# A change to a kernel

A Trainium2 kernel in raw Bass. Each change is traced through the code before it is run; then its result is given, and at the end why.

## The inputs

From the reference program:

~~~python
D_MODEL = 1024
BATCH = 1
SEQ = 512
DEPTH = 1
N_META = 16
ATT_HEADS = 8
ATT_HEAD_DIM = D_MODEL // 16
ATT_WIDTH = ATT_HEADS * ATT_HEAD_DIM
KV_LATENT = D_MODEL // 8
IDX_HEADS = 4
IDX_DIM = D_MODEL // 16
TOPK_MAX = 256
Q_BLOCK = 128
ML_HEADS = 4
ML_V_DIM = D_MODEL // 8
ML_QK_DIM = ML_V_DIM // 2
ML_WIDTH = ML_HEADS * ML_V_DIM
ML_CHUNK = 64
CONV_WIDTH = 4
GATE_SOFTCAP = 15.0
M_INIT = -1e30
D_FF = ((8 * D_MODEL // 3 + 255) // 256) * 256
LN_EPS = 1e-5
IN_SIZES = (ATT_WIDTH, KV_LATENT, IDX_HEADS * IDX_DIM, IDX_DIM, IDX_HEADS,
            2 * ML_HEADS * ML_QK_DIM, ML_WIDTH, ML_WIDTH, ML_HEADS, ML_HEADS)
D_IN = sum(IN_SIZES)
kernel_name = "hymba_dsa_mlstm_macaron_deepnorm"
_drawn_inputs = setup_inputs
def setup_inputs(seed: int = 0) -> dict:
    key = jax.random.key(seed)
    ks = jax.random.split(key, 24)
    beta = (8 * DEPTH) ** -0.25
    f32 = jnp.float32
    def nrm(k, shape, scale):
        return jax.random.normal(k, shape, f32) * scale
    return {
        "x": nrm(ks[0], (BATCH, SEQ, D_MODEL), 1.0),
        "meta_tokens": nrm(ks[1], (N_META, D_MODEL), 1.0),
        "ln1_g": 1.0 + nrm(ks[2], (DEPTH, D_MODEL), 0.02),
        "ln1_b": nrm(ks[3], (DEPTH, D_MODEL), 0.02),
        "ffn1_w_gate": nrm(ks[4], (DEPTH, D_MODEL, D_FF), D_MODEL ** -0.5),
        "ffn1_w_up": nrm(ks[5], (DEPTH, D_MODEL, D_FF), D_MODEL ** -0.5),
        "ffn1_w_down": nrm(ks[6], (DEPTH, D_FF, D_MODEL), D_FF ** -0.5 * beta),
        "w_in": nrm(ks[7], (DEPTH, D_MODEL, D_IN), D_MODEL ** -0.5),
        "w_uk": nrm(ks[8], (DEPTH, ATT_HEADS, ATT_HEAD_DIM, KV_LATENT), ATT_HEAD_DIM ** -0.5),
        "w_uv": nrm(ks[9], (DEPTH, ATT_HEADS, KV_LATENT, ATT_HEAD_DIM), KV_LATENT ** -0.5),
        "kv_norm_g": 1.0 + nrm(ks[10], (DEPTH, KV_LATENT), 0.02),
        "conv_w": nrm(ks[11], (DEPTH, CONV_WIDTH, 2 * ML_HEADS * ML_QK_DIM), CONV_WIDTH ** -0.5),
        "b_igate": nrm(ks[12], (DEPTH, ML_HEADS), 0.1),
        "b_fgate": jnp.linspace(3.0, 6.0, ML_HEADS, dtype=f32)[None, :] + nrm(ks[13], (DEPTH, ML_HEADS), 0.1),
        "ml_norm_g": 1.0 + nrm(ks[14], (DEPTH, ML_WIDTH), 0.02),
        "w_out": nrm(ks[15], (DEPTH, D_MODEL, D_MODEL), D_MODEL ** -0.5 * beta),
        "ln2_g": 1.0 + nrm(ks[16], (DEPTH, D_MODEL), 0.02),
        "ln2_b": nrm(ks[17], (DEPTH, D_MODEL), 0.02),
        "ffn2_w_gate": nrm(ks[18], (DEPTH, D_MODEL, D_FF), D_MODEL ** -0.5),
        "ffn2_w_up": nrm(ks[19], (DEPTH, D_MODEL, D_FF), D_MODEL ** -0.5),
        "ffn2_w_down": nrm(ks[20], (DEPTH, D_FF, D_MODEL), D_FF ** -0.5 * beta),
        "ln3_g": 1.0 + nrm(ks[21], (DEPTH, D_MODEL), 0.02),
        "ln3_b": nrm(ks[22], (DEPTH, D_MODEL), 0.02),
    }
def setup_inputs(seed=0):
    import zlib
    import numpy as np
    out = dict(_drawn_inputs(seed))
    spreads = {}
    factors = {'kv_norm_g': 8.0,
     'b_igate': 64.0,
     'ml_norm_g': 44.838,
     'ln2_g': 2.832,
     'ln2_b': 2.835,
     'ln3_g': 7.568,
     'ln3_b': 7.78}
    for name, (base, spread) in spreads.items():
        noise = np.random.default_rng([zlib.crc32(name.encode()), seed]).standard_normal(out[name].shape)
        drawn = base * np.exp(spread * noise) if base else spread * noise
        out[name] = __import__('jax').numpy.asarray(drawn.astype(out[name].dtype))
    for name, factor in factors.items():
        out[name] = (out[name] * factor).astype(out[name].dtype)
    return out
~~~

## The kernel

This version passes the check below. Parts that the changes do not touch are left out, as marked.

~~~python
from contextlib import ExitStack
import numpy as np
import concourse.bass as bass
from concourse import mybir
F32 = mybir.dt.float32
F32R = mybir.dt.float32r
ALU = mybir.AluOpType
ACT = mybir.ActivationFunctionType
AX = mybir.AxisListType
P = 128
D = 1024
KT = D // P
N_META = 16
SEQ = 512
T = N_META + SEQ
# ... lines 16 to 29 left out
START = [0] + [N_META + P * j for j in range(4)]
ROWS = [N_META] + [P] * 4
NT = len(START)
END = [s + r for s, r in zip(START, ROWS)]
# ... lines 34 to 36 left out
UW = 2048
HALF_W = UW // 2
HALF_FT = FT // 2
DOWN_W = HALF_FT * P
FFN_UNITS = FT + 2 * KT
MIX_UNITS = 14
UNIT0 = {0: 0, 2: FFN_UNITS + MIX_UNITS}
MIX0 = FFN_UNITS
N_PROJ = 10
LATE_UNITS = {1: 12, 3: 13, 5: 14}
GROUPS = 2 * (NT - 1)
VW = ML_DV + 2
V_G = [0, 16]
V_B = [8, 24]
# ... lines 51 to 56 stand in the diff
def build(nc, a, out):
    ctx = ExitStack()
    with ctx:
        def sb(name, shape, dt=F32, scope=ctx):
            return scope.enter_context(nc.sbuf_tensor(name, shape, dt))
        def sem(name):
            return ctx.enter_context(nc.semaphore(name))
        ps = ctx.enter_context(nc.psum_tensor("ps", [P, 8, 512], F32))
# ... lines 65 to 67 left out
        wraw = sb("wraw", [P, 2, UW])
        whi = sb("whi", [P, 2, UW], F32R)
        wlo = sb("wlo", [P, 2, UW], F32R)
        sil = sb("sil", [P, 2, T])
# ... lines 72 to 76 left out
        zsum, ssum = ht[:, 0, :], ht[:, 1, :]
        def cols(v, p):
            return halves(v) if p == 0 else v[:, N_META:T]
        def flat(v, p):
            return v if p == 0 else v[:, N_META:T]
        def bank(b, p):
            return pair(b) if p == 0 else ps[:, b, :]
# ... lines 84 to 87 left out
        def halves(v):
            return v.rearrange("p (b n) -> p b n", b=2)
        split_scope = ExitStack()
        xh = sb("xh", [P, KT, T], F32R, split_scope)
        xl = sb("xl", [P, KT, T], F32R, split_scope)
# ... lines 93 to 97 left out
        with ExitStack() as s:
# ... lines 99 to 102 left out
            cs = sb("cs", [P, NT, 256], F32, s)
# ... lines 104 to 131 left out
        bst3 = sil[:, 0, 0:4 * KT * 6].rearrange("p (j n) -> p j n", j=4)
        mv3 = sil[:, 0, 192:200].rearrange("p (j n) -> p j n", j=4)
        sd3, rstd3 = sil[:, 0, 200:204], sil[:, 0, 204:208]
        SC_OFF = [None] + [sum(END[1:j]) for j in range(1, NT)]
# ... lines 136 to 148 left out
        kw = sil[:, :, :].rearrange("p e t -> p (e t)")[:, 0:1024].rearrange("p (i f) -> p i f", i=4)
        e_arg, k_arg = sil[0:4, 0, :], sil[0:4, 1, :]
# ... lines 151 to 161 left out
        cmat = cs[:, :, 0:LAT]
# ... lines 163 to 176 left out
        w_lo = sem("w_lo")
        w_used = sem("w_used")
        F = []
        for p in range(3):
            names = ["gate_done", "silu_done", "mul_done", "hh_done", "hl_done"] if p != 1 else []
            names += ["z_done"]
            if p != 2:
                names += ["sq_done", "sums_done", "zsum_done", "stats_done", "mu2_done", "var_done", "varc_done",
                          "sd_done", "rstd_done", "sub_done", "norm_done", "hi_done", "aff_done", "split_done"]
            F.append({n: sem(f"{n}{p}") for n in names})
        half_done = sem("half_done")
        proj_evac = sem("proj_evac")
# ... lines 189 to 271 left out
        def filled(eng, use):
            if use % 2 == 0:
                eng.wait_ge(half_done, use // 2 + 1)
            else:
                eng.wait_ge(w_used, MIX0 + use // 2 + 1)
        def keys(r, n, b):
            return ps[0:r, b, 0:n] if n <= 512 else ps[0:r, b:b + 2, 0:n // 2]
        def like_keys(v, n):
            return v if n <= 512 else halves(v)
        def kview(w):
            return w[0].rearrange("(k p) n -> p k n", p=P)
        def slot3(t, s, n):
            return t[:, s, 0:(UW // n if n != P else UW // P) * n].rearrange("p (k n) -> p k n", n=n)
        @block.sync
        def _(sp):
# ... lines 287 to 292 left out
            def slot_free(u, first):
                if not first:
                    sp.wait_ge(w_lo, u - 1)
            def load_gate_up(p, s, f, u, first=False):
                slot_free(u, first)
                g, v = kview(a[f"ffn{p // 2 + 1}_w_gate"]), kview(a[f"ffn{p // 2 + 1}_w_up"])
                dst = wraw[:, s, :].rearrange("p (m k n) -> p m k n", m=2, n=P)
                if first and s == 0:
                    load_inputs(0)
                    sp.dma_start(dst[:, 0], g[:, :, bass.ts(f, P)]).then_inc(gate0_in, 16)
                    for k0 in (0, 4):
                        sp.dma_start(dst[:, 1, k0:k0 + 4], v[:, k0:k0 + 4, bass.ts(f, P)]).then_inc(raw_in[s], 16)
                    return
                sp.dma_start(dst[:, 0], g[:, :, bass.ts(f, P)]).then_inc(raw_in[s], 16)
                sp.dma_start(dst[:, 1], v[:, :, bass.ts(f, P)]).then_inc(raw_in[s], 16)
            def load_down(p, half, m, u):
                slot_free(u, False)
                w = kview(a[f"ffn{p // 2 + 1}_w_down"])
                dst = wraw[:, half, 0:DOWN_W].rearrange("p (k n) -> p k n", n=P)
# ... lines 312 to 314 left out
            def ffn(p):
                u0 = UNIT0[p]
# ... lines 317 to 322 left out
                with sp.Fori(1, FT // 2) as i:
                    for s in range(2):
                        load_gate_up(p, s, 2 * i + s, 2 * i + (u0 + s))
                for half in range(2):
                    load_down(p, half, 0, u0 + FT + half)
                if p == 2:
                    sp.wait_ge(w_used, u0 + FT)
                    sp.dma_start(gb[:, 0, :], a["ln3_g"].broadcast_to([P, D])).then_inc(gb_in, 16)
                    sp.dma_start(gb[:, 1, :], a["ln3_b"].broadcast_to([P, D])).then_inc(gb_in, 16)
                with sp.Fori(1, KT) as m:
                    for half in range(2):
                        load_down(p, half, m, 2 * m + (u0 + FT + half))
            def mixer():
                for n in range(MIX_UNITS):
                    u = MIX0 + n
                    s = u % 2
                    slot_free(u, False)
                    dst = slot3(wraw, s, 256)
                    if n == 1:
                        sp.dma_start(dst[:, :, 0:LAT], w_in[:, :, C_CKV:C_CKV + LAT]).then_inc(raw_in[s], 16)
                        sp.dma_start(dst[:, :, LAT:S_IF], w_in[:, :, C_KI:C_KI + S_IF - LAT]).then_inc(raw_in[s], 16)
                        sp.dma_start(dst[:, :, S_IF:256], w_in[:, :, C_IF:C_IF + 8]).then_inc(raw_in[s], 16)
# ... lines 345 to 347 left out
                    if n < N_PROJ:
                        c0 = {0: C_QI, 2: C_QA, 3: C_QA + 256, 4: C_QK, 5: C_QK + 256, 6: C_V, 7: C_V + 256,
                              8: C_O, 9: C_O + 256}[n]
                        src = w_in[:, :, c0:c0 + 256]
                    else:
                        src = w_out[:, :, (n - N_PROJ) * 256:(n - N_PROJ + 1) * 256]
                    for k0 in (0, 4):
                        sp.dma_start(dst[:, k0:k0 + 4, :], src[:, k0:k0 + 4, :]).then_inc(raw_in[s], 16)
            def load_mixer_params():
                sp.wait_ge(w_used, FFN_UNITS)
# ... lines 358 to 381 left out
        def _(pool):
# ... lines 383 to 392 left out
            def x_lo(k, hi_sem, n, done, p):
                pool.wait_ge(hi_sem, n)
                pool.tensor_tensor(flat(xl[:, k, :], p), flat(x[:, k, :], p), flat(xh[:, k, :], p).bitcast(F32), ALU.subtract)\
                    .then_inc(done, 1)
            def sums(p):
                s = F[p]
# ... lines 399 to 404 left out
                pool.memset(zsum, 0.0).then_inc(s["sums_done"], 1)
                pool.memset(ssum, 0.0).then_inc(s["sums_done"], 1)
                pool.wait_ge(s["sums_done"], 2)
                zs, ss = flat(zsum, p), flat(ssum, p)
                def add(m, sq_slot, n):
                    pool.wait_ge(s["z_done"], n)
                    pool.tensor_tensor(zs, zs, flat(x[:, m, :], p), ALU.add).then_inc(s["zsum_done"], 1)
                    pool.wait_ge(s["sq_done"], n)
                    pool.tensor_tensor(ss, ss, flat(sil[:, sq_slot, :], p), ALU.add).then_inc(s["sums_done"], 1)
# ... lines 414 to 423 left out
            def norm_lo(p):
                for k in range(KT):
                    x_lo(k, F[p]["aff_done"], k + 1, F[p]["split_done"], p)
            def mix_lo(n):
                u = MIX0 + n
                pool.wait_ge(w_hi, u + 1)
                pool.tensor_tensor(wlo[:, u % 2, :], wraw[:, u % 2, :], whi[:, u % 2, :].bitcast(F32), ALU.subtract)\
                    .then_inc(w_lo, 1)
            def mixer():
                pool.wait_ge(w_used, FFN_UNITS)
# ... lines 434 to 449 left out
                pool.wait_ge(w_lo, MIX0 + 2)
                mix_lo(2)
                mix_lo(3)
                for j in range(1, NT):
                    pool.wait_ge(acc_done, 4 * j)
                    d = sc[:, SC_OFF[j] + START[j]:SC_OFF[j] + END[j]]
                    pool.affine_select(out=d, in_=d, compare_op=ALU.is_ge, fill=-MASKED if j == 1 else MASKED, base=0,
                                       pattern=[[-1, P]], channel_multiplier=1).then_inc(idx_masked, 1)
                def causal_mask(j):
                    pool.wait_ge(bias_ready, j)
                    d = sc[:, SC_OFF[j] + START[j]:SC_OFF[j] + END[j]]
# ... lines 461 to 481 left out
                for h in range(ML_H):
                    pool.wait_ge(yml_hi, h + 1)
                    pool.tensor_tensor(xl[:, 4 + h, N_META:T], yml(h), xh[:, 4 + h, N_META:T].bitcast(F32),
                                       ALU.subtract)\
# ... lines 486 to 494 left out
            for i, q in enumerate(POOL_HALVES):
# ... lines 496 to 500 left out
        def _(act):
# ... lines 502 to 506 left out
            def hi(u, s, width, late, first=False):
                act.wait_ge(raw_in[s], landed(u, s, late))
                if not first:
                    act.wait_ge(w_used, u - 1)
                act.activation(whi[:, s, 0:width], wraw[:, s, 0:width], ACT.Copy).then_inc(w_hi, 1)
            def input_hi():
                for k in range(KT):
                    if k == 1:
                        act.wait_ge(gate0_in, 16)
                        act.activation(whi[:, 0, 0:HALF_W], wraw[:, 0, 0:HALF_W], ACT.Copy).then_inc(gate0_hi, 1)
                    if k == KT // 2:
                        act.wait_ge(raw_in[0], 32)
                        act.activation(whi[:, 0, HALF_W:UW], wraw[:, 0, HALF_W:UW], ACT.Copy).then_inc(w_hi, 1)
                    if k == KT - 2:
                        hi(1, 1, UW, False, first=True)
                    act.wait_ge(x_copied, k + 1)
                    act.activation(xh[:, k, :], x[:, k, :], ACT.Copy).then_inc(xin_hi, 1)
            def ffn(p):
                s, u0, late = F[p], UNIT0[p], p > 0
                def hidden(f, e, first):
                    act.wait_ge(s["gate_done"], f + 1)
                    if not first:
                        act.wait_ge(s["mul_done"], f - 1)
                    act.activation(cols(sil[:, e, :], p), bank(4 * e, p), ACT.Silu).then_inc(s["silu_done"], 1)
                    act.wait_ge(s["mul_done"], f + 1)
                    act.activation(flat(hh[:, f, :], p), flat(ht[:, e, :], p), ACT.Copy).then_inc(s["hh_done"], 1)
                hidden(0, 0, True)
                hi(u0 + 2, 0, UW, late)
                hidden(1, 1, True)
                with act.Fori(1, FT // 2 - 1) as i:
                    for e in range(2):
                        hi(2 * i + (u0 + 1 + e), 1 - e, UW, late)
                        hidden(2 * i + e, e, False)
                hi(u0 + FT - 1, 1, UW, late)
                hidden(FT - 2, 0, False)
                hi(u0 + FT, 0, DOWN_W, late)
                hidden(FT - 1, 1, False)
                hi(u0 + FT + 1, 1, DOWN_W, late)
                hi(u0 + FT + 2, 0, DOWN_W, late)
                with act.Fori(0, KT // 2 - 1) as i:
                    for e in range(2):
# ... lines 548 to 550 left out
                        hi(2 * m + (u0 + FT + 3), 1, DOWN_W, late)
                        hi(2 * m + (u0 + FT + 4), 0, DOWN_W, late)
# ... lines 553 to 556 left out
                hi(u0 + FT + 15, 1, DOWN_W, late)
                if p == 0:
                    hi(MIX0, 0, UW, late)
                    square(p, KT - 1, 1)
                    hi(MIX0 + 1, 1, UW, True)
# ... lines 562 to 564 left out
            def copy_rows(m, e):
                act.wait_ge(z_turned, m + 1)
                act.activation(zrow[:, :, bass.ts(m, P)], ps[:, 4 + e, :].rearrange("p (j c) -> p j c", j=4), ACT.Copy)\
                    .then_inc(z_copied, 1)
            def square(p, m, e):
                s = F[p]
                act.wait_ge(s["z_done"], m + 1)
                act.wait_ge(s["sums_done"], m + 1)
                act.activation(flat(sil[:, e, :], p), flat(x[:, m, :], p), ACT.Square).then_inc(s["sq_done"], 1)
# ... lines 574 to 580 stand in the diff
                    act.wait_ge(s["norm_done"], k + 1)
                    if k == 0:
                        act.wait_ge(vec_ready, 1)
                    g, b = vec[:, V_G[p] + k:V_G[p] + k + 1], vec[:, V_B[p] + k:V_B[p] + k + 1]
                    xk = flat(x[:, k, :], p)
                    act.activation(flat(xh[:, k, :], p), xk, ACT.Identity, bias=b, scale=g).then_inc(s["hi_done"], 1)
                    act.activation(xk, xk, ACT.Identity, bias=b, scale=g).then_inc(s["aff_done"], 1)
            def proj_out(n, src, dst, func=ACT.Copy):
                filled(act, n)
                act.activation(dst, src, func).then_inc(proj_evac, 1)
            def mixer():
                for c in range(2):
                    proj_out(c, ps[:, 2 * c, :], qi[:, c, N_META:T])
# ... lines 594 to 602 stand in the diff
                for c in range(2):
                    act.wait_ge(ki_turned, c + 1)
                    r = slice(64 * c, 64 * c + 64)
                    act.activation(kit[r, 0:END[3]], ps[r, 4 + 2 * c, 0:END[3]], ACT.Copy)
                    act.activation(kit[r, END[3]:T], ps[r, 5 + 2 * c, 0:P], ACT.Copy).then_inc(ki_ready, 1)
                proj_out(4, ps[:, 0, :], qa[:, 0, N_META:T])
                for k in range(4 * (NT - 1)):
# ... lines 610 to 613 left out
                    src = keys(ROWS[j], END[j], 4 + 2 * (k % 2))
                    dst = like_keys(sil[0:ROWS[j], k % 2, 0:END[j]], END[j])
                    act.activation(dst, src, ACT.Relu).then_inc(relu_done, 1)
# ... lines 617 to 622 left out
                act.activation(ct[:, 0:END[3]], ps[:, 4, 0:END[3]], ACT.Copy)
                act.activation(ct[:, END[3]:T], ps[:, 5, 0:P], ACT.Copy).then_inc(ct_ready, 1)
                hi(MIX0 + 4, 0, UW, False)
                for c in range(2):
                    proj_out(6 + c, ps[:, 2 * c, :], qa[:, 2 + c, N_META:T])
                hi(MIX0 + 5, 1, UW, True)
                act.wait_ge(pad_ready, 1)
                def qk_out(n):
                    for c in range(2):
                        proj_out(2 * n + c, pair(2 * c), halves(up[:, 2 * (n - 4) + c, CONV - 1:CONV - 1 + T]))
                    hi(MIX0 + n + 2, n % 2, UW, True)
                def v_out(n, part):
# ... lines 635 to 638 left out
                    else:
                        proj_out(2 * n + 1, ps[:, 2, 0:256].rearrange("p (h v) -> p h v", h=2),
                                 v1[:, 4, h0:h0 + 2, 0:ML_DV])
                        hi(MIX0 + n + 2, n % 2, UW, True)
# ... lines 643 to 650 left out
                def copy_num(j):
                    for c, b in ((0, 4), (1, 7)):
                        act.wait_ge(num_done, 2 * (j - 1) + c + 1)
                        act.activation(nums[:, c::2, j - 1, :], ps[:, b, 0:2 * VW].rearrange("p (h v) -> p h v", h=2),
                                       ACT.Copy).then_inc(num_copied, 1)
# ... lines 656 to 658 left out
                act.activation(tok[:, :, 0:4], tt[:, :, 0:4], ACT.Copy)
# ... lines 660 to 677 left out
                hi(MIX0 + 10, 0, UW, True)
# ... lines 679 to 683 left out
                hi(MIX0 + 11, 1, UW, True)
                copy_num(4)
                for h in range(ATT_H):
# ... lines 687 to 690 left out
                    act.activation(ql[:, h, N_META:T], ps[:, 4 + h % 4, :], ACT.Copy).then_inc(ql_ready, 1)
                attention()
                for m in range(KT):
                    square(1, m, m % 2)
                    if m in LATE_UNITS:
                        hi(MIX0 + LATE_UNITS[m], LATE_UNITS[m] % 2, UW, True)
                hi(UNIT0[2] + 1, 1, UW, True)
            def mlstm_hi(h):
                act.wait_ge(yml_ready, h + 1)
                act.activation(xh[:, 4 + h, N_META:T], yml(h), ACT.Copy).then_inc(yml_hi, 1)
            def attention():
                def exps(G, qs):
                    j, g = 1 + G // 2, G % 2
                    n = END[j]
                    for q in qs:
# ... lines 706 to 712 left out
                        act.activation(pbuf[G % 2][:, q, 0:n], sil[:, k % 2, 0:n], ACT.Exp,
                                       bias=nmax[:, j, h:h + 1], scale=ATT_SCALE,
                                       accum_out=rsum[:, j, h:h + 1]).then_inc(p_ready, 1)
                def copy_odd(G, tiles):
                    for i in tiles:
                        t = TP0[G] + i
                        if t % 2 == 1:
# ... lines 720 to 722 left out
                            act.activation(pt_flat[0:ROWS[i], 512:1024], ps[0:ROWS[i], 1, :], ACT.Copy)\
                                .then_inc(pt_odd, 1)
                late = None
                for G in range(GROUPS + 1):
# ... lines 727 to 735 left out
                    if G >= 1:
# ... lines 737 to 741 left out
                        act.activation(olt[g], ps[:, 3, :], ACT.Copy).then_inc(ol_ready, 1)
# ... lines 743 to 748 left out
            def att_hi(j):
                act.wait_ge(yt_turned, j)
                act.activation(xh[:, 0:4, START[j]:END[j]], ps[:, 2, :].rearrange("p (c r) -> p c r", c=4),
                               ACT.Copy).then_inc(ya_hi, 1)
# ... lines 753 to 760 left out
            for i, q in enumerate(POOL_HALVES):
                act.wait_ge(centred, q + 1)
                act.activation(half_row(zrow, q), half_row(zrow, q), ACT.Copy, scale=rstd3[:, q // 2:q // 2 + 1])\
                    .then_inc(scaled, 1)
        @block.tensor
        def _(pe):
            def split_product(s, col, k, b, first, last, data, p=0, passes=(0, 1, 2)):
                w_h, w_l = whi[:, s, col:col + P], wlo[:, s, col:col + P]
                a_h, a_l = data
                for n, (w, v) in enumerate(((w_h, a_h), (w_l, a_h), (w_h, a_l))):
                    if n in passes:
                        for e, width, mov in moving(v[:, k, :], p):
                            mm = pe.matmul(ps[:, b + e, 0:width], w, mov, start=(first and n == 0), stop=(last and n == 2))
                return mm
            X = (xh, xl)
            def turn(k):
# ... lines 777 to 779 left out
                if k % 4 == 0:
                    pe.wait_ge(rows_in[k // 4], 16 * 2)
                for j in range(NT):
                    dst = ps[:, b, START[j]:END[j]] if j < 4 else ps[:, b + 1, 0:P]
                    tp = pe.transpose(dst, xin[0:ROWS[j], j, k * P:(k + 1) * P], ident[0:ROWS[j], 0:ROWS[j]])
                tp.then_inc(x_turned, 1)
# ... lines 786 to 799 stand in the diff
                    for k in range(4):
                        turn(k)
                    pe.wait_ge(gate0_lo, 1)
                    first_unit(range(4), (0,))
                    pe.wait_ge(w_lo, 1)
                    first_unit((0, 1), (1,))
                    turn(4)
                    first_unit((2,), (1,))
                    turn(5)
                    first_unit((3,), (1,))
                    turn(6)
                    first_unit((4,), (0, 1))
                    turn(7)
                    first_unit((5, 6, 7), (0, 1))
# ... lines 814 to 820 stand in the diff
                        pe.wait_ge(s["mul_done"], f - 1)
                    for m in range(2):
# ... lines 823 to 829 stand in the diff
                def down(m, b, u):
                    for half in range(2):
                        pe.wait_ge(w_lo, u + (half + 1))
                        for k in range(HALF_FT):
                            kk = half * HALF_FT + k
                            if isinstance(m, int) and m == 0 and kk == FT - 1:
                                pe.wait_ge(s["hl_done"], FT)
                            mm = split_product(half, k * P, kk, b, kk == 0, kk == FT - 1, (hh, hl), p)
                        mm.then_inc(w_used, 1)
                        if p == 2 and half == 0 and not (isinstance(m, int) and m == 0):
                            turn_z(m - 1, 5 - b // 2, m)
                def turn_z(m, b, n):
                    pe.wait_ge(s["z_done"], n)
                    if not (isinstance(m, int) and m == 0):
                        pe.wait_ge(z_copied, m)
                    for j in range(4):
                        mm = pe.transpose(ps[:, b, j * P:(j + 1) * P], ht[:, b - 4, START[j + 1]:END[j + 1]], ident[:, :])
# ... lines 847 to 849 left out
                for m in range(2):
                    down(m, 2 * m, u0 + FT + 2 * m)
# ... lines 852 to 854 left out
                with pe.Fori(1, KT // 2) as i:
                    for e in range(2):
                        pe.wait_ge(s["z_done"], 2 * i + (e - 1))
                        down(2 * i + e, 2 * e, 4 * i + (u0 + FT + 2 * e))
                if p == 2:
                    turn_z(KT - 1, 5, KT)
            def keep_warm(n):
                for _ in range(n):
                    pe.matmul(ps[:, 0, 0:P], mean_w[:, :], mean_w[:, :], start=True, stop=True)
            def stats(p):
                s = F[p]
# ... lines 866 to 875 stand in the diff
                    mm.then_inc(s["stats_done"], 1)
            def by_feature(n, use, mc, p=0):
                u = MIX0 + n
                for k in range(KT):
                    mm = split_product(u % 2, k * 256 + mc * P, k, 2 * (use % 2), k == 0, k == KT - 1, X, p)
                mm.then_inc(w_used if use % 2 else half_done, 1)
            def by_token(dst, j, w_h, w_l):
                for k in range(KT):
                    t0 = START[j]
                    v_h, v_l = xh[:, k, t0:t0 + P], xl[:, k, t0:t0 + P]
                    for n, (v, w) in enumerate(((v_h, w_h(k)), (v_l, w_h(k)), (v_h, w_l(k)))):
                        mm = pe.matmul(dst, v, w, start=(k == 0 and n == 0), stop=(k == KT - 1 and n == 2))
                return mm
            def bank_pair_free(use):
                if use >= 2:
                    pe.wait_ge(proj_evac, use - 1)
            def unit(n, p=0):
                pe.wait_ge(w_lo, MIX0 + n + 1)
                for c in range(2):
                    bank_pair_free(2 * n + c)
                    by_feature(n, 2 * n + c, c, p)
            def unit_v(n):
                u = MIX0 + n
                s = u % 2
                pe.wait_ge(w_lo, u + 1)
                for j in range(NT):
                    if j in (0, 4):
                        bank_pair_free(2 * n + j // 4)
                    mm = by_token(ps[:, j // 2, (j % 2) * 256:(j % 2) * 256 + 256], j,
                                  lambda k: whi[:, s, k * 256:(k + 1) * 256], lambda k: wlo[:, s, k * 256:(k + 1) * 256])
# ... lines 906 to 921 stand in the diff
                for k in range(4):
                    q_a0(k)
                pe.wait_ge(proj_evac, 4)
                for c in range(2):
                    for j in range(NT):
                        b, o = (4 + 2 * c, START[j]) if j < 4 else (5 + 2 * c, 0)
                        c0 = S_KI - 64 * c
                        mm = pe.transpose(ps[:, b, o:o + ROWS[j]], cs[0:ROWS[j], j, c0:c0 + P], ident[0:ROWS[j], 0:ROWS[j]])
# ... lines 930 to 932 left out
                mm.then_inc(half_done, 1)
                pe.wait_ge(ki_ready, 2)
                bank_pair_free(5)
                for k in range(4 * (NT - 1)):
# ... lines 937 to 940 left out
                    cols = 1 if n <= 512 else 2
                    for e in range(cols):
                        w = n // cols
                        mm = pe.matmul(ps[0:ROWS[j], 4 + 2 * (k % 2) + e, 0:w], qi[r0:r0 + 64, h // 2, START[j]:END[j]],
                                       qi[r0:r0 + 64, 2, e * w:(e + 1) * w], start=True, stop=True)
                    mm.then_inc(idx_done, 1)
                    if k % 2 == 1:
                        kk = k // 2
                        mm = split_product((MIX0 + 2) % 2, kk * 256 + P, kk, 2, kk == 0, kk == KT - 1, X, 1)
                mm.then_inc(w_used, 1)
                pe.wait_ge(w_lo, MIX0 + 4)
                bank_pair_free(6)
# ... lines 953 to 955 left out
                for j in range(NT):
                    dst = ps[:, 4, START[j]:END[j]] if j < 4 else ps[:, 5, 0:P]
                    mm = pe.transpose(dst, cmat[0:ROWS[j], j, :], ident[0:ROWS[j], 0:ROWS[j]])
                mm.then_inc(ct_turned, 1)
                pe.wait_ge(gate_act, 1)
                def turn_rows(src, b):
                    for j in range(NT):
                        dst = ps[0:4, b, START[j]:END[j]] if j < 4 else ps[0:4, b + 1, 0:P]
                        mm = pe.transpose(dst, src[0:ROWS[j], j, 0:4], ident[0:ROWS[j], 0:ROWS[j]])
# ... lines 965 to 968 left out
                bank_pair_free(7)
# ... lines 970 to 972 left out
                for j in range(NT):
                    for c, src in ((0, ig_row), (4, b_row), (8, k_arg)):
                        mm = pe.transpose(ps[:, 6, 12 * j + c:12 * j + c + 4], src[:, START[j]:START[j] + P], ident[0:4, 0:4])
# ... lines 976 to 984 left out
                unit_v(6)
# ... lines 986 to 988 left out
                unit_v(7)
# ... lines 990 to 1013 left out
            def out_product(n, c, ks, first):
                m = 2 * (n - N_PROJ) + c
                s = (MIX0 + n) % 2
                if first:
                    pe.wait_ge(w_lo, MIX0 + n + 1)
                    if m >= 4:
                        pe.wait_ge(F[1]["z_done"], m - 3)
                for k in ks:
                    mm = split_product(s, k * 256 + c * P, k, 4 + m % 4, first and k == ks[0], not first and k == ks[-1], X, 1)
                if not first:
                    mm.then_inc(w_used if c else half_done, 1)
            def o_half(use, k0=0, k1=KT):
                n, c = 8 + (use - 16) // 2, use % 2
                if k0 == 0:
                    pe.wait_ge(w_lo, MIX0 + n + 1)
                    bank_pair_free(use)
                for k in range(k0, k1):
                    mm = split_product((MIX0 + n) % 2, k * 256 + c * P, k, 2 * c, k == 0, k == KT - 1, X, 1)
                if k1 == KT:
                    mm.then_inc(w_used if c else half_done, 1)
# ... lines 1034 to 1038 left out
            def turn_keys():
                pe.wait_ge(esp_ready, 2)
                pe.wait_ge(qk_ready, 4)
                for i in range(4):
                    for c in range(2):
                        o = (i % 2) * 256 + c * P
                        mm = pe.transpose(ps[0:ROWS[i], 4 + 3 * (i // 2), o:o + P], qk[:, 2 + c, START[i]:END[i]], ident[:, :])
# ... lines 1046 to 1049 left out
            def state_steps():
                pe.wait_ge(kw_ready, 4)
                pe.wait_ge(proj_evac, 16)
# ... lines 1053 to 1059 left out
            def scores(j):
# ... lines 1061 to 1064 left out
                for h in range(ML_H):
                    r0 = 64 * (h % 2)
                    mm = pe.matmul(ps[:, 5 + h % 2, (h // 2) * P:(h // 2 + 1) * P], qk[r0:r0 + 64, 2 + h // 2, START[j]:END[j]],
                                   qk[r0:r0 + 64, h // 2, START[j]:END[j]], start=True, stop=True)
# ... lines 1069 to 1097 left out
            def turn_mlstm():
                pe.wait_ge(proj_evac, 2 * N_PROJ)
# ... lines 1100 to 1104 left out
            def attention():
                def scores(k):
# ... lines 1107 to 1114 left out
                    for e in range(parts):
                        mm = pe.matmul(ps[:, 4 + 2 * (k % 2) + e, 0:w], ql[:, h, START[j]:END[j]],
                                       ct[:, e * w:(e + 1) * w], start=True, stop=True)
                    mm.then_inc(s_done, 1)
                def turn(G, i):
# ... lines 1120 to 1124 left out
                    for q in range(4):
                        mm = pe.transpose(ps[0:ROWS[i], t % 2, q * P:(q + 1) * P], pbuf[G % 2][:, q, START[i]:END[i]],
# ... lines 1127 to 1190 left out
        def _(dve):
# ... lines 1192 to 1196 left out
            def lo(u, s, width):
                dve.wait_ge(w_hi, u + 1)
                dve.tensor_tensor(wlo[:, s, 0:width], wraw[:, s, 0:width], whi[:, s, 0:width].bitcast(F32), ALU.subtract)\
                    .then_inc(w_lo, 1)
            def inputs():
                for k in range(KT):
                    b = 4 + 2 * (k % 2)
                    if k in (3, 4):
                        w = slice(0, HALF_W) if k == 3 else slice(HALF_W, UW)
                        dve.wait_ge(gate0_hi if k == 3 else w_hi, 1)
                        dve.tensor_tensor(wlo[:, 0, w], wraw[:, 0, w], whi[:, 0, w].bitcast(F32), ALU.subtract)\
                            .then_inc(gate0_lo if k == 3 else w_lo, 1)
# ... lines 1209 to 1211 left out
            def residual(p, m, b, c):
                if p == 1:
                    filled(dve, 2 * N_PROJ + m)
                else:
                    dve.wait_ge(w_used, 2 * m + (UNIT0[p] + FT + 2))
                z = cols(x[:, m, :], p)
                if p == 2 and not (isinstance(m, int) and m < 2):
                    dve.wait_ge(z_turned, m - 1)
                dve.scalar_tensor_tensor(ht[:, b // 2, N_META:T] if p == 2 else z, bank(b, p), c, z, ALU.mult, ALU.add)\
                    .then_inc(F[p]["z_done"], 1)
            def ffn(p):
                s, u0 = F[p], UNIT0[p]
                def hidden(f, e):
                    dve.wait_ge(w_used, f + (u0 + 1))
                    dve.wait_ge(s["silu_done"], f + 1)
                    dve.tensor_tensor(cols(ht[:, e, :], p), bank(4 * e + 2, p), cols(sil[:, e, :], p), ALU.mult)\
                        .then_inc(s["mul_done"], 1)
                    dve.wait_ge(s["hh_done"], f + 1)
                    dve.tensor_tensor(flat(hl[:, f, :], p), flat(ht[:, e, :], p), flat(hh[:, f, :], p).bitcast(F32), ALU.subtract)\
                        .then_inc(s["hl_done"], 1)
                if p == 0:
                    lo(u0 + 1, 1, UW)
                hidden(0, 0)
                lo(u0 + 2, 0, UW)
                hidden(1, 1)
                with dve.Fori(1, FT // 2 - 1) as i:
                    for e in range(2):
                        lo(2 * i + (u0 + 1 + e), 1 - e, UW)
                        hidden(2 * i + e, e)
                lo(u0 + FT - 1, 1, UW)
                hidden(FT - 2, 0)
                lo(u0 + FT, 0, DOWN_W)
                hidden(FT - 1, 1)
                lo(u0 + FT + 1, 1, DOWN_W)
                lo(u0 + FT + 2, 0, DOWN_W)
                for m in range(2):
# ... lines 1248 to 1250 left out
                    lo(2 * m + (u0 + FT + 3), 1, DOWN_W)
                    lo(2 * m + (u0 + FT + 4), 0, DOWN_W)
# ... lines 1253 to 1255 left out
                with dve.Fori(1, KT // 2 - 1) as i:
                    for e in range(2):
# ... lines 1258 to 1261 left out
                        lo(2 * m + (u0 + FT + 3), 1, DOWN_W)
                        lo(2 * m + (u0 + FT + 4), 0, DOWN_W)
# ... lines 1264 to 1266 left out
                lo(u0 + FT + 15, 1, DOWN_W)
                if p == 0:
                    lo(MIX0, 0, UW)
# ... lines 1270 to 1278 left out
            def norm_rows():
# ... lines 1280 to 1285 left out
                def centre(q):
                    v = half_row(zrow, q)
                    dve.scalar_tensor_tensor(v, v, mv3[:, q // 2, 0:1], gb[:, 0, (q % 2) * 512:(q % 2 + 1) * 512],
                                             ALU.subtract, ALU.mult).then_inc(centred, 1)
# ... lines 1290 to 1298 left out
                    centre(q)
                    if q - 1 not in POOL_HALVES:
                        finish(q - 1)
                finish(7)
            def norm(p):
                s = F[p]
# ... lines 1305 to 1315 stand in the diff
                centre(1)
                dve.wait_ge(s["sd_done"], 1)
                dve.reciprocal(var, flat(sil[:, 1, :], p)).then_inc(s["rstd_done"], 1)
                dve.wait_ge(s["rstd_done"], 1)
                for k in range(KT):
                    if 2 <= k + 1 < KT:
# ... lines 1322 to 1327 stand in the diff
                dve.wait_ge(par_in, 16 * 5)
                dve.tensor_tensor(gate[:, :, :], cs[:, :, S_IF:S_IF + 8], bg[:, :].unsqueeze(1).broadcast_to([P, NT, 8]), ALU.add)\
                    .then_inc(gate_in, 1)
                sq = qk_flat[:, 0:NT * LAT].rearrange("p (j c) -> p j c", j=NT)
                link(dve.tensor_tensor(sq, cmat, cmat, ALU.mult))
                link(dve.tensor_reduce(crms[:, 0, :], sq, AX.X, ALU.add))
# ... lines 1334 to 1339 left out
                for k in range(4 * (NT - 1)):
                    j, h = 1 + k // 4, k % 4
                    dst = sc[:, SC_OFF[j]:SC_OFF[j] + END[j]]
                    dve.wait_ge(relu_done, k + 1)
                    src = sil[:, k % 2, 0:END[j]]
                    if h == 0:
                        dve.tensor_scalar(dst, src, wi[:, j, 0:1], None, ALU.mult).then_inc(acc_done, 1)
                    else:
                        dve.wait_ge(acc_done, k)
                        dve.scalar_tensor_tensor(dst, src, wi[:, j, h:h + 1], dst, ALU.mult, ALU.add).then_inc(acc_done, 1)
            def drop_lowest():
                w = sc[:, SC_OFF[1]:SC_OFF[1] + END[1]]
                back = sil[:, 0, 0:END[1]]
# ... lines 1353 to 1368 left out
            def gate_rows():
# ... lines 1370 to 1378 left out
                link(dve.tensor_tensor(ig_row, ig_row, b_row, ALU.subtract))
                link(dve.tensor_tensor_scan(m_row, ig_row, ig_row, -1.0e30, ALU.max, ALU.max))
                link(dve.tensor_scalar(lf_row, m_row, -1.0, None, ALU.mult))
                for j in range(1, NT):
                    dve.tensor_scalar(e_arg[:, START[j]:END[j]], lf_row[:, START[j]:END[j]], m_row[:, START[j] - 1:START[j]],
                                      None, ALU.add)
                for j in range(NT):
                    dve.tensor_scalar(k_arg[:, START[j]:END[j]], ig_row[:, START[j]:END[j]], lf_row[:, END[j] - 1:END[j]],
                                      None, ALU.add)
                dve.scalar_tensor_tensor(b_row, b_row, -1.0, m_row, ALU.mult, ALU.subtract).then_inc(row_ready, 1)
            def convolve():
                for c in range(4):
                    dve.wait_ge(proj_evac, 8 + c + 1)
                    for t in range(CONV):
                        tap = vec[:, V_CONV + 4 * t + c:V_CONV + 4 * t + c + 1]
                        src = up[:, c, t:t + T]
                        if t == 0:
                            ins = dve.tensor_scalar(qk[:, c, :], src, tap, None, ALU.mult)
                        else:
                            ins = dve.scalar_tensor_tensor(qk[:, c, :], src, tap, qk[:, c, :], ALU.mult, ALU.add)
# ... lines 1399 to 1433 left out
            def mlstm():
# ... lines 1435 to 1465 left out
                for h in range(ML_H):
                    for j in range(4):
                        q = h * 4 + j
                        v = nums[:, h, j, 0:ML_DV]
                        ins = dve.tensor_scalar(v, v, mv[:, q, 0:1], mls[:, 2, q:q + 1], ALU.subtract, ALU.mult)
# ... lines 1471 to 1477 left out
            def attention():
                def masked(k):
# ... lines 1480 to 1486 left out
                    dst, msk = (like_keys(v, n) for v in (sil[:, k % 2, 0:n], sc[:, SC_OFF[j]:SC_OFF[j] + n]))
                    dve.tensor_tensor_reduce(dst, keys(P, n, 4 + 2 * (k % 2)), msk, 1.0, -3.0e38, ALU.add, ALU.max,
# ... lines 1489 to 1501 left out
                def att_lo(j):
                    dve.wait_ge(ya_hi, j)
                    dve.tensor_tensor(xl[:, 0:4, START[j]:END[j]], ps[:, 2, :].rearrange("p (c r) -> p c r", c=4),
                                      xh[:, 0:4, START[j]:END[j]].bitcast(F32), ALU.subtract).then_inc(ya_lo, 1)
# ... lines 1506 to 1530 left out
                            att_lo(late)
                        late = last_tile if (G - 1) % 2 else None
                    if G < 4:
                        select(4, 8 + 2 * G, 10 + 2 * G)
                normalise(late)
                att_lo(late)
# ... lines 1537 to 1543 stand in the diff
            select(2)
            dve.wait_ge(tok_ready, 1)
            arguments(0)
            arguments(1)
            convolve()
            decayed_queries()
# ... lines 1550 to 1552 left out
            select(3)
            states()
            mlstm()
            attention()
            for m in range(KT):
                residual(1, m, 4 + m % 4, 1.0 / ALPHA)
# ... lines 1559 to 1565 stand in the diff
        "kv_norm_g", "conv_w", "b_igate", "b_fgate", "ml_norm_g", "w_out", "ln2_g", "ln2_b",
        "ffn2_w_gate", "ffn2_w_up", "ffn2_w_down", "ln3_g", "ln3_b"]
def kernel(**inputs):
    import concourse.bacc as _bacc
    from concourse.bass_utils import run_bass_kernel_spmd as _run
    nc = _bacc.Bacc("TRN2", target_bir_lowering=False, num_devices=1)
# ... lines 1572 to 1580 left out
~~~

## The check

Each version is built for the chip and then run in the instruction-level simulator with its race detector on. The run must end, and the outputs must be finite and agree with the reference within bounds. A version can fail by a data race, a semaphore race, a deadlock, NaN or inf, wrong values, a read of memory that it has not written, or a refusal by the build. The simulator fills memory that was never written with NaN and refuses most reads of bytes that still belong to an earlier tile.

## Change 1, to the kernel above

~~~diff
--- before.py
+++ after.py
@@ -51,6 +51,9 @@
 V_MLG, V_CONV = 32, 36
 NV = V_CONV + CONV * 4
 WARM_START, WARM_NORM = 10, 32
+STREAM_K = 4
+MEAN_BANK = (4, 5)
+TOKEN_BANKS = (1, 3, 6, 7)
 MASKED, TAKEN, UNPICKED = -2.0e38, -3.0e38, -1.0e30
 ABSENT = 3.2e38
 DROPS = END[1] - TOPK
@@ -574,7 +577,7 @@
             def norm(p):
                 s = F[p]
                 act.wait_ge(s["stats_done"], 1)
-                act.activation(cols(sil[:, 0, :], p), bank(4, p), ACT.Square).then_inc(s["mu2_done"], 1)
+                act.activation(cols(sil[:, 0, :], p), bank(MEAN_BANK[p], p), ACT.Square).then_inc(s["mu2_done"], 1)
                 act.wait_ge(s["varc_done"], 1)
                 act.activation(flat(sil[:, 1, :], p), flat(sil[:, 0, :], p), ACT.Sqrt).then_inc(s["sd_done"], 1)
                 for k in range(KT):
@@ -594,9 +597,11 @@
                 hi(MIX0 + 2, 0, UW, False)
                 for n, (j0, j1) in ((2, (0, 4)), (3, (4, 5))):
                     filled(act, n)
-                    src = ps[:, 0:2, :] if n == 2 else ps[:, 2, 0:256]
-                    dst = cs[:, j0:j1, :].rearrange("p j n -> p (j n)")
-                    act.activation(halves(dst) if n == 2 else dst, src, ACT.Copy).then_inc(proj_evac, 1)
+                    if n == 2:
+                        act.activation(cs[:, 0:2, :], ps[:, 1:4:2, 0:256], ACT.Copy)
+                        act.activation(cs[:, 2:4, :], ps[:, 6:8, 0:256], ACT.Copy).then_inc(proj_evac, 1)
+                    else:
+                        act.activation(cs[:, 4, :], ps[:, 2, 0:256], ACT.Copy).then_inc(proj_evac, 1)
                 hi(MIX0 + 3, 1, UW, True)
                 act.wait_ge(c_ms, 1)
                 act.activation(crms[:, 1, :], crms[:, 0, :], ACT.Sqrt).then_inc(c_sd, 1)
@@ -786,14 +791,15 @@
             def ffn(p):
                 s, u0 = F[p], UNIT0[p]
                 x_hi, x_ready = (xin_hi, x_split) if p == 0 else (F[1]["hi_done"], F[1]["split_done"])
-                def first_unit(ks, ms):
+                def first_unit(ks, ms, fs=(0,)):
                     for k in ks:
                         for passes, done in (((0, 1), x_hi), ((2,), x_ready)):
                             pe.wait_ge(done, k + 1)
-                            for m in ms:
-                                mm = split_product(0, m * KT * P + k * P, k, 2 * m, k == 0, k == KT - 1, X, p, passes)
-                                if k == KT - 1 and passes == (2,):
-                                    mm.then_inc(w_used if m else s["gate_done"], 1)
+                            for f in fs:
+                                for m in ms:
+                                    mm = split_product(f, m * KT * P + k * P, k, 4 * f + 2 * m, k == 0, k == KT - 1, X, p, passes)
+                                    if k == KT - 1 and passes == (2,):
+                                        mm.then_inc(w_used if m else s["gate_done"], 1)
                 if p == 0:
                     pe.wait_ge(const_ready, 2)
                     keep_warm(WARM_START)
@@ -814,7 +820,10 @@
                     pe.wait_ge(x_copied, KT)
                 else:
                     pe.wait_ge(w_lo, u0 + 1)
-                    first_unit(range(KT), (0, 1))
+                    first_unit(range(STREAM_K), (0, 1))
+                    pe.wait_ge(w_lo, u0 + 2)
+                    first_unit(range(STREAM_K), (0, 1), (1,))
+                    first_unit(range(STREAM_K, KT), (0, 1), (0, 1))
                 def gate_up(f, u, e):
                     pe.wait_ge(w_lo, u + 1)
                     if not isinstance(f, int):
@@ -823,7 +832,8 @@
                         for k in range(KT):
                             mm = split_product(e, m * KT * P + k * P, k, 4 * e + 2 * m, k == 0, k == KT - 1, X, p)
                         mm.then_inc(w_used if m else s["gate_done"], 1)
-                gate_up(1, u0 + 1, 1)
+                if p == 0:
+                    gate_up(1, u0 + 1, 1)
                 with pe.Fori(1, FT // 2) as i:
                     for e in range(2):
                         gate_up(2 * i + e, 2 * i + (u0 + e), e)
@@ -866,10 +876,11 @@
                 pe.wait_ge(s["sums_done"], KT + 1)
                 if p == 0:
                     pe.wait_ge(vec_ready, 1)
-                for b, v in ((4, zsum), (6, ssum)):
+                b0 = MEAN_BANK[p]
+                for b, v in ((b0, zsum), (b0 + 2, ssum)):
                     for e, width, mov in moving(v, p):
                         pe.matmul(ps[:, b + e, 0:width], mean_w[:, :], mov, start=True, stop=False)
-                for b, v, done in ((4, x[:, KT - 1, :], "z_done"), (6, sil[:, (KT - 1) % 2, :], "sq_done")):
+                for b, v, done in ((b0, x[:, KT - 1, :], "z_done"), (b0 + 2, sil[:, (KT - 1) % 2, :], "sq_done")):
                     pe.wait_ge(s[done], KT)
                     for e, width, mov in moving(v, p):
                         mm = pe.matmul(ps[:, b + e, 0:width], mean_w[:, :], mov, start=False, stop=True)
@@ -906,16 +917,36 @@
                     if j >= 3:
                         mm.then_inc(half_done if j == 3 else w_used, 1)
             def mixer():
-                s = MIX0 % 2
+                def first_features(ks):
+                    for k in ks:
+                        for passes, done in (((0, 1), "hi_done"), ((2,), "split_done")):
+                            pe.wait_ge(F[0][done], k + 1)
+                            for c in range(2):
+                                mm = split_product(MIX0 % 2, k * 256 + c * P, k, 2 * c, k == 0, k == KT - 1, X, 1, passes)
+                                if k == KT - 1 and passes == (2,):
+                                    mm.then_inc(w_used if c else half_done, 1)
+                def first_tokens(ks):
+                    sl = (MIX0 + 1) % 2
+                    for k in ks:
+                        w_h, w_l = (v[:, sl, k * 256:(k + 1) * 256] for v in (whi, wlo))
+                        pe.wait_ge(F[0]["split_done"], k + 1)
+                        for j, b in enumerate(TOKEN_BANKS):
+                            t0 = START[j]
+                            v_h, v_l = xh[:, k, t0:t0 + P], xl[:, k, t0:t0 + P]
+                            for n, (v, w) in enumerate(((v_h, w_h), (v_l, w_h), (v_h, w_l))):
+                                mm = pe.matmul(ps[:, b, 0:256], v, w, start=(k == 0 and n == 0), stop=(k == KT - 1 and n == 2))
+                    return mm
                 pe.wait_ge(w_lo, MIX0 + 1)
-                for k in range(KT):
-                    for passes, done in (((0, 1), "hi_done"), ((2,), "split_done")):
-                        pe.wait_ge(F[0][done], k + 1)
-                        for c in range(2):
-                            mm = split_product(s, k * 256 + c * P, k, 2 * c, k == 0, k == KT - 1, X, 1, passes)
-                            if k == KT - 1 and passes == (2,):
-                                mm.then_inc(w_used if c else half_done, 1)
-                unit_v(1)
+                first_features(range(STREAM_K))
+                pe.wait_ge(w_lo, MIX0 + 2)
+                first_tokens(range(STREAM_K))
+                for k in range(STREAM_K, KT):
+                    first_features((k,))
+                    mm = first_tokens((k,))
+                mm.then_inc(half_done, 1)
+                bank_pair_free(3)
+                by_token(ps[:, 2, 0:256], NT - 1, lambda k: whi[:, (MIX0 + 1) % 2, k * 256:(k + 1) * 256],
+                         lambda k: wlo[:, (MIX0 + 1) % 2, k * 256:(k + 1) * 256]).then_inc(w_used, 1)
                 pe.wait_ge(w_lo, MIX0 + 3)
                 bank_pair_free(4)
                 q_a0 = lambda k: split_product((MIX0 + 2) % 2, k * 256, k, 0, k == 0, k == KT - 1, X, 1)
@@ -1305,11 +1336,11 @@
                 eps = EPS / ALPHA ** 2
                 def centre(k):
                     z = cols(x[:, k, :], p)
-                    dve.tensor_tensor(z, z, bank(4, p), ALU.subtract).then_inc(s["sub_done"], 1)
+                    dve.tensor_tensor(z, z, bank(MEAN_BANK[p], p), ALU.subtract).then_inc(s["sub_done"], 1)
                 var = flat(sil[:, 0, :], p)
                 dve.wait_ge(s["stats_done"], 2)
                 dve.wait_ge(s["mu2_done"], 1)
-                dve.tensor_tensor(cols(sil[:, 0, :], p), bank(6, p), cols(sil[:, 0, :], p), ALU.subtract).then_inc(s["var_done"], 1)
+                dve.tensor_tensor(cols(sil[:, 0, :], p), bank(MEAN_BANK[p] + 2, p), cols(sil[:, 0, :], p), ALU.subtract).then_inc(s["var_done"], 1)
                 dve.wait_ge(s["var_done"], 1)
                 dve.tensor_scalar(var, var, eps, eps, ALU.add, ALU.max).then_inc(s["varc_done"], 1)
                 centre(0)
@@ -1322,6 +1353,8 @@
                         centre(k + 1)
                     dve.wait_ge(s["sub_done"], k + 1)
                     dve.tensor_tensor(flat(x[:, k, :], p), flat(x[:, k, :], p), var, ALU.mult).then_inc(s["norm_done"], 1)
+                    if k == STREAM_K - 1:
+                        lo(MIX0 + 1 if p == 0 else UNIT0[2] + 1, 1, UW)
             def index_scores():
                 dve.wait_ge(proj_evac, 4)
                 link(dve.tensor_scalar(wi[:, :, :], cs[:, :, S_WI:S_WI + 4], IDX_SCALE, None, ALU.mult))
@@ -1537,7 +1570,6 @@
             inputs()
             ffn(0)
             norm(0)
-            lo(MIX0 + 1, 1, UW)
             index_scores()
             drop_lowest()
             gate_rows()
@@ -1559,7 +1591,6 @@
                 if m in LATE_UNITS:
                     lo(MIX0 + LATE_UNITS[m], LATE_UNITS[m] % 2, UW)
             norm(1)
-            lo(UNIT0[2] + 1, 1, UW)
             ffn(2)
             norm_rows()
 _INS = ["x", "meta_tokens", "ln1_g", "ln1_b", "ffn1_w_gate", "ffn1_w_up", "ffn1_w_down", "w_in", "w_uk", "w_uv",
~~~

### Trace

**1. Inventory, in diff order.**
- Constants: `STREAM_K = 4`, `MEAN_BANK = (4, 5)`, `TOKEN_BANKS = (1, 3, 6, 7)`.
- ScalarE `norm`: the mean is read at bank `MEAN_BANK[p]`: pair 4,5 at p=0, bank 5 at p=1.
- ScalarE mixer: the copies of uses 2 and 3 into `cs` come from banks 1,3, then 6,7, then 2.
- PE `first_unit`: new parameter `fs`; banks `4*f + 2*m`; slots `f`.
- PE `ffn`, p=2: wait for `w_lo` u0+2, then units 0 and 1 interleaved from k=4.
- PE `gate_up(1, ...)` only for p=0.
- PE `stats`: banks b0 and b0+2, so 5 and 7 at p=1.
- PE mixer: `first_features` (banks 0, 2), `first_tokens` (banks 1, 3, 6, 7), then j=4 into bank 2.
- VectorE `norm`: the new bank numbers, and `lo(...)` moved inside at k=3.
- VectorE main: both later `lo` calls removed.

**2. Mixer counters.** Here D_FF = 2816, so FT = 22, FFN_UNITS = MIX0 = 38, and UNIT0[2] = 52. At k=7, c=0 raises `half_done` to 1 and c=1 raises `w_used` to 39. `first_tokens((7,))` then gives `half_done` 2, and the j=4 product gives `w_used` 40. `filled` expects 1, 39, 2, 40 for uses 0 to 3. These agree. `bank_pair_free(3)` waits for `proj_evac` 2, which follows ScalarE's read of bank 2 in `proj_out(1, ...)`. ScalarE reaches that copy after `w_used` 39, without needing the j=4 product, so no cycle forms.

**3. Do four token groups disturb the feature groups?** The features use banks 0 and 2 with 512-wide movings at p=1. The tokens use banks 1, 3, 6, 7. Each open group has a bank to itself. The Trainium skill's PSUM page says that `first_mm` clears bits only over the bank it writes and its quadrants, so interleaving at k=4..7 keeps the sums.

**4. Are banks 6 and 7 free at the first token write?** VectorE reads `bank(6, 0)` in the variance step, then waits for `var_done`. `norm_done`, `aff_done` and `split_done` form a chain from there, and `first_tokens` waits for `split_done` 1. Banks 1 and 3 held down products, whose residuals ended before the statistics, since `stats` waits for `z_done` 8. VectorE keeps reading 4,5 in `centre`, and these are outside TOKEN_BANKS.

**5. `cs` copies.** `ps[:, 1:4:2, 0:256]` names banks 1 and 3 and matches `cs[:, 0:2, :]`. `ps[:, 6:8, 0:256]` matches `cs[:, 2:4, :]`. ScalarE may read PSUM. The first copy has no increment, but ScalarE's queue is strict FIFO and the second copy carries `proj_evac` 3. PE writes banks 4 to 7 only after `pe.wait_ge(proj_evac, 4)`. `q_a0` writes bank 0, which was evacuated at `proj_evac` 1.

**6. Can the moved `lo` block VectorE?** At p=0 it needs `w_hi` 40, which comes from `hi(MIX0 + 1, 1, UW, True)`. That call stands in ScalarE's `ffn(0)` after `square(p, KT - 1, 1)` and waits for `raw_in[1]` and `w_used` 38. At p=1, `lo(53, 1, UW)` needs `w_hi` 54, from `hi(UNIT0[2] + 1, 1, UW, True)` at the end of ScalarE's mixer. PE's waits for `w_lo` 40 and 54 are then met. LATE_UNITS entry 14 supplies count 53. There is no cycle, and the order of the increments is kept.

**7. Interleaved units at p=2.** f=0 uses banks 0, 2 and f=1 uses banks 4, 6. At k=7 the order is gate f=0, `w_used` 53, gate f=1, `w_used` 54. VectorE still reads bank 5 for `centre(5..7)` while PE writes 4 and 6. The banks are disjoint, which explains MEAN_BANK[1] = 5. `gate_up(1)` is replaced exactly once.

**8. What did banks 5 and 7 hold before `stats(1)`?** `out_product` writes `4 + m % 4`. The output chunks are m=0 → 4, 1 → 5, 2 → 6, 3 → 7, 4 → 4, 5 → 5, 6 → 6, 7 → 7. VectorE drains them with `residual(1, m, 4 + m % 4, 1.0 / ALPHA)`. The last chunk, m=7, is therefore read from bank 7. That read comes after `filled(dve, 27)`, i.e. `w_used` 52, and it increments `z_done` to 8.

**9. What must PE see before it overwrites bank 7?** `stats` begins with `pe.wait_ge(s["sums_done"], KT + 1)`, a wait for 9. `sums_done` gets 2 from the memsets and 1 from each `add`. `square` waits for `m + 1`, so m=7 waits for 8, i.e. adds 0..5, when slot 1's m=5 square has been consumed. The value 9 is adds 0..6. Add 6 waits for `z_done` 7 and `sq_done` 7, and neither includes residual 7. The later `pe.wait_ge(s[done], KT)` and the separate operand `x[:, KT - 1, :]` confirm that chunk 7 is deliberately absent from the sums.

**10. Trip through `stats(1)`.** With b0 = 5, the first loop is `((5, zsum), (7, ssum))`. Its second matmul writes `ps[:, 7, 0:512]` with `start=True, stop=False`. Only afterwards does the second loop wait for `z_done` 8. PE issues its own m=7 product first, but VectorE's read of that product is a different engine's access. Nothing in steps 8 or 9 orders that read before the write.
Before the change the banks were 4 and 6. Their last chunks, m=4 and m=6, are covered by `z_done` 7 through the pool's add 6. Bank 5 (m=5) is covered in the same way. Bank 7 is the one not covered.

**11. Could another wait cover it?** The call site of `stats(1)` is left out, with possibly a `keep_warm` before it. `keep_warm` itself contains no wait, and warming delays PE without ordering anything. A `z_done` 8 wait at the call would make the `z_done` wait inside `stats` pointless, but it cannot be excluded. The printed lines give only `z_done` 7. The bank rule on the PSUM page also counts a TensorE write against a VectorE read in one bank and quadrant as a collision.

**12. Weighing.** Mixer streaming, counters, weight halves and p=2 streaming all close. The remaining fault is the overwrite of bank 7 by the partial `ssum` product while VectorE may still be reading chunk 7. If it passed the detector, x chunk 7 could take wrong numbers, but the unordered pair is met first. The forecast is a data race on PSUM bank 7 in the second normalisation's statistics.

Verdict before the run: it fails with a data race (chance of passing: 10 in 100).

### Result

The version failed with a data race.

~~~text
PsumBankConflict: PSUM bank conflict (core 0): DVE READ(ps) and the earlier PE WRITE(ps) both use PSUM bank 7, partitions 0-31, and nothing orders them: the earlier instruction is PE instruction #4635 and engine DVE is only synchronized with PE instructions through #4633.
Prior Instruction I-4062 :  PE Matmult out=[dt.float32@ps_set+3584:[[4096, 128], [1, 512]]] in=[dt.float32@ht_set+544:[[1056, 128], [1, 512]], dt.float32@mean_w_set:[[128, 128], [1, 128]]] start_tensor_calc=True stop_tensor_calc=False tile_size=(128, 128) tile_position=(0, 0) 
Current Instruction I-5607 : DVE TensorScalarPtr wait:S[w_used]>=52 out=[dt.float32@x_set+3712:[[4224, 128], [1, 512]]] in=[dt.float32@ps_set+3584:[[4096, 128], [1, 512]], 0.8408964152537146, dt.float32@x_set+3712:[[4224, 128], [1, 512]]] op0=AluOpType.mult reverse0=False op1=AluOpType.add reverse1=False apply_transpose=False is_tensor_scalar_addr=False is_scalar_tensor_tensor=True is_tensor_tensor_scan=False negate_second_output=False  update:S[z_done1]++1
~~~

## Trying a fix

Step 10 found it: `mean_w` times `ht_set+544`, which is `ssum`, is written at `ps_set+3584`, bank 7, unordered with VectorE's `w_used` >= 52 read for `x_set+3712`, chunk 7. The product must wait for `z_done` 8; `zsum` in bank 5 need not.

~~~diff
--- before.py
+++ after.py
@@ -879,4 +879,6 @@
                 b0 = MEAN_BANK[p]
                 for b, v in ((b0, zsum), (b0 + 2, ssum)):
+                    if p == 1 and b != b0:
+                        pe.wait_ge(s["z_done"], KT)
                     for e, width, mov in moving(v, p):
                         pe.matmul(ps[:, b + e, 0:width], mean_w[:, :], mov, start=True, stop=False)
~~~

`residual(1, 7, ...)` raises `z_done` to 8 when its read of bank 7 ends, so the `ssum` product then follows it. That residual needs only products already issued, so no cycle forms. Bank 5 stays ordered through the pool's add 6, and no count or bank number changes. The remaining risk is a second fault hidden in the interleaved second feed-forward part or in left-out lines; passing is likely. Chance of passing: 88 in 100.

The patched version passed the check.

The run confirms that, with one wait added, the change passes the check; the patched version was not run on a chip. The wait supplies the missing order, so the patch cures the fault. It gives up one overlap at p=1: the partial `ssum` product can no longer run before the residual of chunk 7 ends. At p=0 nothing changes, because the condition asks for `p == 1`; no wait is needed there, since those residuals read banks 0 to 3.

## Why change 1 failed

The deciding rule, from the PSUM page of the Trainium skill, is that two engines may not touch one bank and quadrant unordered. Before the change the statistics wrote banks 4 and 6, whose last readers were already covered by the pool's add 6.

A chip could suffer too: the page gives `PSUM_COLLISION` and wrong reads, and an early matmul overwrites chunk 7.

The trace in hindsight. The forecast before the run was right. Steps 8 to 10 decided it, and their numbers hold when recounted. Step 11 rested on the left-out call site of `stats(1)`; the message settles that no covering wait stands there. Two sentences of the trace are false as worded, though their conclusions hold. Step 4 says that the residuals end before the statistics, but only the later matmuls of `stats` wait for `z_done` 8; the tokens are safe because they follow the finished statistics. Step 5 says that PE writes banks 4 to 7 only after `proj_evac` 4, but `first_tokens` writes banks 6 and 7 before it, ordered as step 4 says; the wait covers the next writes. The patched version keeps the rest of the change as it was, so its pass supports, in the simulator only, the closures of steps 2 to 7, the strided copy `ps[:, 1:4:2, 0:256]` of step 5 included. No second fault showed behind the first.

To carry over. When a product moves to another PSUM bank, find the last access by another engine to each new bank and check that a wait, directly or through a chain of waits, orders it before the first matmul that writes the bank. A wait that was enough for banks 4 and 6 says nothing about bank 7.
